# A change to a kernel

A Trainium2 kernel in Tile. Each change is traced through the code before it is run; then its result is given, and at the end why.

## The inputs

From the reference program:

~~~python
D_MODEL = 1024
BATCH = 1
SEQ = 512
DEPTH = 1
D_MIX = D_MODEL
D_LRU = D_MIX // 2
LRU_BLOCKS = 8
LRU_BLOCK = D_LRU // LRU_BLOCKS
CONV_WIDTH = 4
LRU_C = 8.0
N_HEADS = 8
N_KV_HEADS = 2
GQA_GROUP = N_HEADS // N_KV_HEADS
HEAD_DIM = (D_MIX - D_LRU) // N_HEADS
D_ATTN = N_HEADS * HEAD_DIM
WINDOW = 128
BLOCK_Q = 128
D_FF = 2816
RMS_EPS = 1e-6
D_IN = 2 * D_LRU + (N_HEADS + 2 * N_KV_HEADS) * HEAD_DIM
MASK_VALUE = -1e30
DEPTH_2 = 2
GRID_W = 64
CTX_LEN = 256
N_MIXERS = 4
D_FF_2 = -(-8 * D_MODEL // (3 * 256)) * 256
DEEPNORM_ALPHA = (2 * DEPTH_2) ** 0.25
DEEPNORM_BETA = (8 * DEPTH_2) ** -0.25
LN_EPS = 1e-5
ROPE_BASE = 10000.0
CHUNK = 64
NEG_INF = -1e30
RET_HEADS = 4
RET_DK = D_MODEL // RET_HEADS
RET_DV = 2 * RET_DK
NA_HEADS = 16
NA_DH = D_MODEL // NA_HEADS
NA_WIN_ROWS = 8
NA_WIN_COLS = 16
NA_QBLOCK_W = 16
NA_BAND_W = NA_QBLOCK_W + NA_WIN_COLS
MLA_HEADS = 16
MLA_NOPE = 64
MLA_ROPE = 32
MLA_V = 64
MLA_Q_LORA = 512
MLA_KV_LORA = 256
MLA_QBLOCK = 128
def setup_inputs(seed=0):
    out = dict(first_inputs(seed))
    for name, value in second_inputs(seed + 1).items():
        if name != "x":
            out[name + "_2"] = value
    return out
def setup_inputs(seed=0):
    import zlib
    import numpy as np
    out = dict(_drawn_inputs(seed))
    spreads = {}
    factors = {'b_rg': 23.322,
     'b_ig': 8.0,
     'ffn2_post_g': 3.373,
     'ada_b_2': 5.858,
     'ln_g_2': 2.856,
     'ln_b_2': 2.764,
     'na_rpb_2': 64.0}
    for name, (base, spread) in spreads.items():
        noise = np.random.default_rng([zlib.crc32(name.encode()), seed]).standard_normal(out[name].shape)
        drawn = base * np.exp(spread * noise) if base else spread * noise
        out[name] = __import__('jax').numpy.asarray(drawn.astype(out[name].dtype))
    for name, factor in factors.items():
        out[name] = (out[name] * factor).astype(out[name].dtype)
    return out
~~~

## The kernel

This version passes the check below. Parts that the changes do not touch are left out, as marked.

~~~python
import numpy as np
from contextlib import ExitStack
import concourse.bass as bass
import concourse.tile as tile
from concourse import mybir
from concourse.masks import make_identity
F = mybir.dt.float32
R = mybir.dt.float32r
AF = mybir.ActivationFunctionType
OP = mybir.AluOpType
AX = mybir.AxisListType
PSUM = bass.MemoryType.PSUM
P = 128
KT = 8
T = 512
TC = 256
NF = 22
RMS_EPS = 1e-6
LN_EPS = 1e-5
# ... lines 20 to 29 stand in the diff
    n = -(-nk // 4)
    per = -(-nk // n)
    return [(i, min(i + per, nk)) for i in range(0, nk, per)]
class Weights:
# ... lines 34 to 42 stand in the diff
            n = ap.shape[1]
            t = self.pool.tile([P, 512], F, tag="wr", name=f"wr{self.nd}", bufs=self.nraw)
            self.nc.sync.dma_start(out=t[:, :n], in_=ap)
            self.raw[self.nd] = t
# ... lines 47 to 72 stand in the diff
    open_pools = []
    def spool(name, **kw):
        g = tc.tile_pool(name=name, bufs=1, reuse_waits="tile", **kw)
        p = g.__enter__()
        open_pools.append(g)
        return p
# ... lines 79 to 97 stand in the diff
        slabs("win", d["w_in"][m])
    slabs("bd", d["bd"])
# ... lines 100 to 108 stand in the diff
        if h:
            slabs("ro", d["ret_o"][h - 1])
# ... lines 111 to 119 stand in the diff
    slabs("nv", d["na_v"][0])
    for p in range(8):
        if 1 <= p < 7:
            for m in range(2):
                slabs("nqk", d["na_qk"][p + 1, m])
        if p % 2 and p < 7:
            slabs("nv", d["na_v"][(p + 1) // 2])
# ... lines 127 to 134 stand in the diff
    def pmm():
        return psm.tile([P, 512], F, tag="mm", name="mm", bufs=4)
# ... lines 137 to 140 left out
    def t2(w=512):
        return base.tile([P, 512], F, tag="t2", name="t2", bufs=5)[:, :w]
    def tiny(n=8, tag="tiny", bufs=8):
        return base.tile([P, 16], F, tag=tag, name=tag, bufs=bufs)[:, :n]
# ... lines 145 to 149 left out
    mlat = base.tile([P, 2, 48], F, name="mlat")
    mctx = base.tile([P, 2, 48], F, name="mctx")
    def v(name, k=0, n=1):
        return vec[:, vcol[name] + k : vcol[name] + k + n]
    x = [base.tile([P, T], F, name=f"x{k}") for k in range(KT)]
    aH = [base.tile([P, T], R, name=f"aH{k}") for k in range(KT)]
    aL = [base.tile([P, T], R, name=f"aL{k}") for k in range(KT)]
    acc = base.tile([P, T], F, name="acc")
    acc2 = base.tile([P, T], F, name="acc2")
    accc = base.tile([P, TC], F, name="accc")
    rpre = base.tile([P, T], F, name="rpre")
    def yc(k, shape=(P, T), dt=F):
        return base.tile(list(shape), dt, tag=f"yc{k}", name=f"yc{k}")
    def mm3(ps, wh, wl, xh, xl, start, stop):
# ... lines 164 to 175 stand in the diff
    def mul(o, a, b):
        dve.tensor_tensor(out=o, in0=a, in1=b, op=OP.mult)
    def add(o, a, b, e=None):
        (e or dve).tensor_tensor(out=o, in0=a, in1=b, op=OP.add)
    def sub(o, a, b):
        dve.tensor_tensor(out=o, in0=a, in1=b, op=OP.subtract)
    def stt(o, a, s, b, op0, op1, e=None):
        (e or dve).scalar_tensor_tensor(out=o, in0=a, scalar=s, in1=b, op0=op0, op1=op1)
# ... lines 184 to 186 left out
        ps = psmall()
# ... lines 188 to 200 left out
    def adv(ch, n=1):
        for _ in range(n):
            next(ch, None)
    def finish(ch):
        for _ in ch:
            pass
    def sq_acc(a, src, first):
        if first:
            act.activation(out=a, in_=src, func=AF.Square)
        else:
# ... lines 211 to 230 stand in the diff
        yield from stat(acc2[:, cs], cs.stop - cs.start, 1024, RMS_EPS, 1.0, res)
        act.copy(rpre[:, cs], res[0])
    def no_tail(cs):
        return
        yield
    def ln_chain(z, a1, a2, oh, ol, w, scale, shift, xs, xb):
# ... lines 237 to 239 left out
        for m in range(KT):
            sub(z[m], z[m], pm[:, :w])
            sq_acc(a2, z[m], m == 0)
            if m % 2:
# ... lines 244 to 266 stand in the diff
            if chain is not None:
                adv(chain)
        if chain is not None:
            finish(chain)
        cs = HALVES[1]
        for k in range(KT):
            for ws, ps in zip(wss, pss):
                wh, wl = ws[k // 4]
                ks = slice((k % 4) * P, (k % 4 + 1) * P)
                mm3(ps[:, cs], wh[:, ks], wl[:, ks], aH[k][:, cs], aL[k][:, cs], k == 0, k == KT - 1)
        cts = []
        if ctx_ops is not None:
            if ctx_chain is not None:
                finish(ctx_chain)
            for j in range(n - ctx_n, n):
                if len(cts) % 2 == 0:
                    pc = pax()
# ... lines 284 to 293 stand in the diff
        for c, (f0, f1) in enumerate(chunks):
            hs, hc = [], []
            for f in range(f0, f1):
                gu, guc = [], []
                if ctx is not None and not pendc:
                    pc = pax()
                for i in range(2):
                    if pend:
                        gu.append(pend.pop(0))
                        if ctx is not None:
                            guc.append(pendc.pop(0))
# ... lines 305 to 319 stand in the diff
                    t = t2()
                    mul(t, g[:], rpre[:])
                    act.activation(out=s, in_=t, func=AF.Silu)
                    s2 = t2()
                    pool.tensor_tensor(out=s2, in0=s, in1=rpre[:], op=OP.mult)
                    mul(h, s2, u[:])
                else:
                    act.activation(out=s, in_=g[:], func=AF.Silu)
                    mul(h, s, u[:])
                split(hh[:], hl[:], h)
# ... lines 330 to 337 stand in the diff
                    mul(h, s, u)
                    split(hh[:], hl[:], h)
                    hc.append((hh, hl))
            nk = f1 - f0
            ns, per = len(parts(nk)), parts(nk)[0][1]
# ... lines 343 to 366 stand in the diff
    def post_evac(y, nc_last):
        def evac(m, cs, ps, c):
            if c == 0:
                act.copy(y[m][:, cs], ps)
            else:
                add(y[m][:, cs], y[m][:, cs], ps)
            if c == nc_last:
                sq_acc(acc[:, cs], y[m][:, cs], m == 0)
        return evac
# ... lines 376 to 382 left out
    def ada_work(todo):
# ... lines 384 to 389 left out
        act.activation(out=cc[:], in_=cc[:], func=AF.Silu)
        tiles = {}
# ... lines 392 to 405 stand in the diff
                        continue
                    junk = ap.tile([P, 1024], F, tag="junk", name="junk", bufs=1)
                    dve.scalar_tensor_tensor(out=junk[:], in0=t[:], scalar=1.0, in1=c[:], op0=OP.mult, op1=OP.mult, accum_out=m[:, l, i : i + 1])
# ... lines 409 to 431 stand in the diff
    y = [yc(k) for k in range(KT)]
# ... lines 433 to 442 stand in the diff
    sink = mx.tile([P, 8], F, name="sink")
    nc.scalar.dma_start(out=sink[:], in_=d["sinks"].broadcast_to([P, 8]))
    xl, _ = first_jobs("win", 4, ch)
    lam = v("lam", 0, 4)
    la = [tiny(4, "lam", 7) for _ in range(7)]
# ... lines 448 to 455 left out
    for n in (13, 11, 9, 7, 5, 3, 1):
        mul(la[4], la[4], la[3])
        dve.tensor_scalar(out=la[4], in0=la[4], scalar1=1.0 / n, scalar2=None, op0=OP.add)
    mul(la[4], la[4], la[2])
    dve.tensor_scalar(out=la[5], in0=lam, scalar1=0.0, scalar2=8.0, op0=OP.min, op1=OP.mult)
    s8 = mx.tile([P, 4], F, name="s8")
# ... lines 462 to 477 stand in the diff
    pool.memset(f32(kL[:, 0:128]), 0.0)
    vH = [mx.tile([P, 4, P], R, name=f"vH{i}") for i in range(2)]
    vL = [mx.tile([P, 4, P], R, name=f"vL{i}") for i in range(2)]
    for i in range(2):
        for t in (vH[i], vL[i]):
# ... lines 483 to 489 stand in the diff
    mul(t, ps[:], rpre[:])
    split(kH[:, 128:], kL[:, 128:], t)
    ps = win()
    vt = t2()
    mul(vt, ps[:], rpre[:])
    qH, qL = [], []
    for j in range(4):
        ps = win()
# ... lines 498 to 503 left out
        if j == 0:
# ... lines 505 to 507 left out
            pt = pt.rearrange("p (n c) -> p n c", n=4)
            for i in range(2):
# ... lines 510 to 540 stand in the diff
        t = t2()
# ... lines 542 to 552 stand in the diff
            qs, ks = slice(n * P, (n + 1) * P), slice(n * P, n * P + 256)
            for j in range(2):
# ... lines 555 to 578 left out
        for kt in kts:
            for i in range(2):
# ... lines 581 to 588 stand in the diff
                if len(pts) > 1:
                    vh, vl, h, l = pts[-2]
                    mm3(po[:], vh, vl, h[:], l[:], len(pts) == 2, False)
        vh, vl, h, l = pts[-1]
# ... lines 593 to 601 stand in the diff
    r_lru = rpre
    r_at = mx.tile([P, T], F, name="r_at")
    res = []
# ... lines 605 to 614 stand in the diff
            cha = stat(acc[:], T, 512, RMS_EPS, 1.0, res)
            adv(cha, 2)
        if m == 2:
# ... lines 618 to 641 stand in the diff
        return lambda m: tile_[:, l, 8 * i + m : 8 * i + m + 1]
    add(mlat[:, 0, 0:40], mlat[:, 0, 0:40], v("ada_b", 0, 40))
    add(mctx[:, 0, 0:40], mctx[:, 0, 0:40], v("ada_b", 0, 40))
# ... lines 645 to 659 stand in the diff
        nc.sync.dma_start(out=xcx[k][:], in_=d["ctxT"][k])
    add(mlat[:, 0, 40:48], mlat[:, 0, 40:48], v("ada_b", 40, 8))
    add(mctx[:, 0, 40:48], mctx[:, 0, 40:48], v("ada_b", 40, 8))
    add(mlat[:, 1], mlat[:, 1], v("ada_b", 48, 48))
# ... lines 664 to 680 left out
    j_l00, r_00 = joined(mlat, 0, 0, 0, 4, 3), resid(0, 0)
# ... lines 682 to 684 left out
    j_l10, r_10 = joined(mlat, 1, 0, 1, 4, 3), resid(1, 0)
    cH, cL = [], []
# ... lines 687 to 697 left out
    CS = slice(0, TC)
# ... lines 699 to 703 left out
    def res_evac(gl, gc, n_last):
        def evac(m, cs, ps, c):
            z = xcx[m][:] if cs is None else x[m][:, cs]
            g = (gc if cs is None else gl)(m)
            stt(z, ps, g, z, OP.mult, OP.add)
            if c == n_last:
                sum_acc(accc[:] if cs is None else acc[:, cs], z, m == 0)
        return evac
    def ln_lat(cs, j, r):
        return ln_chain(view(x, cs), acc[:, cs], acc2[:, cs], view(aH, cs), view(aL, cs), cs.stop - cs.start, *j, *r)
    def ln_ctx(j, r):
        return ln_chain([t[:] for t in xcx], accc[:], rpre[:, CS], cH, cL, TC, *j, *r)
    pss, cts = first_jobs("rqk", 4, ch, (cH, cL), 4, ctx_in())
    rp = spool("ret")
# ... lines 718 to 724 left out
    def ret_out(h, yH, yL, ycH, ycL):
        for m in range(8):
            ws = W.many("ro", 1)
            ps = pmm()
# ... lines 729 to 735 stand in the diff
        if h:
            pss, cts = [], []
            for m in range(4):
                ws = W.many("rqk", 2)
                ps = pmm()
                job(ps[:], ws, aH, aL, ALL)
                pss.append(ps)
# ... lines 743 to 753 stand in the diff
            p1, p2 = pss[2 * n : 2 * n + 2]
            if n == 0:
                oh = [rp.tile([P, T], R, tag=f"q{i}H", name="qH") for i in range(2)]
                ol = [rp.tile([P, T], R, tag=f"q{i}L", name="qL") for i in range(2)]
                oc = [rp.tile([P, 2, TC], R, tag=f"qc{i}", name="qc") for i in range(2)]
                hl = [(oh[i][:], ol[i][:]) for i in range(2)]
                hc = [(oc[i][:, 0], oc[i][:, 1]) for i in range(2)]
            else:
                oh = [rp.tile([P, T + TC], R, tag=f"k{i}H", name="kH") for i in range(2)]
                ol = [rp.tile([P, T + TC], R, tag=f"k{i}L", name="kL") for i in range(2)]
# ... lines 764 to 781 left out
        for k in range(KT):
            (wh, wl), = W.many("rv", 1)
            for s, ps in enumerate(pvs):
                if s < 4:
                    xh, xl_ = aH[k][:, s * P : (s + 1) * P], aL[k][:, s * P : (s + 1) * P]
# ... lines 787 to 792 stand in the diff
        dve.tensor_scalar(out=G[:], in0=g2, scalar1=0.0, scalar2=lg[:, h : h + 1], op0=OP.max, op1=OP.mult)
        dve.tensor_scalar(out=g2, in0=g2, scalar1=0.0, scalar2=nlg[:, 4 + h : 5 + h], op0=OP.min, op1=OP.mult)
        add(G[:], G[:], g2)
        act.activation(out=G[:], in_=G[:], func=AF.Exp)
        add(G[:, 384:512], G[:, 384:512], ident[:])
        C = rp.tile([P, 2, T], F, tag="C", name="C")
# ... lines 799 to 809 left out
        for s, ps in enumerate(pvs):
# ... lines 811 to 814 left out
        (ql, qc, _, _), (_, _, kh, kl) = qk
# ... lines 816 to 829 left out
        ps = scores(0, ql, T)
        for s in range(6):
            D = G[:, 384 - 128 * s : 896 - 128 * s] if s < 4 else C[:, s - 4]
# ... lines 833 to 840 left out
        yr = [rp.tile([P, T], F, tag=f"q{j // 2}{'HL'[j % 2]}", name="yr") for j in range(4)]
# ... lines 842 to 850 left out
        for i in range(2):
            act.copy(yrc[i].rearrange("p a b -> p (a b)"), pyc[i][:])
            for a in range(2):
                sq_acc(rpre[:, CS], yrc[i][:, a], i + a == 0)
# ... lines 855 to 868 stand in the diff
                act.copy(rl[:, 0], res[0])
                adv(stc, 2)
                finish(stc)
                act.copy(rl[:, 1, CS], res[1])
            hh = rp.tile([P, T], R, tag=f"v{j}H", name="yH")
            ll = rp.tile([P, T], R, tag=f"v{j}L", name="yL")
# ... lines 875 to 881 left out
            if j % 2 == 0:
                tt = [rp.tile([P, 2, TC], R, tag=f"v{4 + j // 2}{'HL'[i]}", name="ycx") for i in range(2)]
            hh, ll = tt[0][:, j % 2], tt[1][:, j % 2]
            s = t2(TC)
            act.activation(out=s, in_=ct, func=AF.Silu)
            mul(s, s, rl[:, 1, CS])
            mul(s, s, yrc[j // 2][:, j % 2])
            split(hh, ll, s)
# ... lines 890 to 918 stand in the diff
    dr = spool("dr", space=bass.MemoryType.DRAM)
    nmask = na.tile([P, 4, 32], F, name="nmask")
    nc.scalar.dma_start(out=nmask[:], in_=d["nmask"])
    evac_na = res_evac(mod(mlat, 1, 2), None, 1)
    qs, ks, kcs, vbs, vcs, os_ = {}, {}, {}, {}, {}, {}
    def q_evac(p, ps):
        t = t2()
        act.activation(out=t.rearrange("p (c r q) -> p c r q", c=4, r=8), in_=ps.rearrange("p (r c q) -> p c r q", r=8, c=4), func=AF.Copy, scale=0.125)
        hh = na.tile([P, T], R, tag="qH", name="qH", bufs=2)
# ... lines 928 to 931 left out
        hh = na.tile([P, T], R, tag="kH", name="kH", bufs=2)
# ... lines 933 to 938 left out
    def qk_jobs(p):
        for m in range(2):
            ws = W.many("nqk", 2)
# ... lines 942 to 952 stand in the diff
        ws = W.many("nv", 4)
        scr = dr.tile([T, 256], F, tag="scr", name="scr", bufs=2)
        vc = [na.tile([P, 2, 2, 192], R, tag="vc", name="vc", bufs=3) for _ in range(2)]
        for s in range(6):
# ... lines 957 to 959 left out
            for k in range(KT):
                wh, wl = ws[k // 2]
# ... lines 962 to 977 left out
            if s == 3:
                sv = scr.rearrange("(k r c) f -> k r c f", k=2, r=4, c=64)
                for i in range(2):
                    vb = na.tile([P, 8, P], F, tag="vb", name="vb", bufs=3)
                    for c in range(4):
                        for kt in range(2):
# ... lines 984 to 989 stand in the diff
        oh, ol = [os_[2 * g + i][0] for i in range(2)], [os_[2 * g + i][1] for i in range(2)]
        for m in range(8):
            if m % 2 == 0:
# ... lines 993 to 999 stand in the diff
        qh, ql = qs[p]
# ... lines 1001 to 1062 left out
        hh = na.tile([P, T], R, tag="oH", name="oH", bufs=2)
# ... lines 1064 to 1073 left out
    for p in range(8):
# ... lines 1075 to 1082 left out
        at = attend(p)
        adv(at)
        if p == 0:
            finish(v_jobs(0))
        for _ in at:
# ... lines 1088 to 1112 stand in the diff
        yield from ln_chain(view(x, cs), acc[:, cs], acc2[:, cs], None, None, cs.stop - cs.start, None, None, g11, b11)
        for k in range(KT):
            nc.sync.dma_start(out=out[k][:, cs], in_=x[k][:, cs])
    ch = ffn(ch, CH_A, False, evac_f1, last_chain)
# ... lines 1117 to 1138 left out
    I = {k: np.asarray(a) for k, a in inputs.items()}
    A = {"xT": tiles_T(I["x"][0]), "ctxT": tiles_T(I["ctx_2"][0])}
    perm = np.arange(512).reshape(2, 4, 64).transpose(1, 0, 2).reshape(-1)
    vecs, vcol, at = [], {}, 0
# ... lines 1143 to 1155 left out
        for c, (f0, f1) in enumerate(chunks):
# ... lines 1157 to 1189 left out
    na_o = [slab_rows(I["na_w_out_2"][256 * g : 256 * (g + 1)]) for g in range(4)]
# ... lines 1191 to 1210 left out
~~~

## The check

Each version is built for the chip and then run in the instruction-level simulator with its race detector on. The run must end, and the outputs must be finite and agree with the reference within bounds. A version can fail by a data race, a semaphore race, a deadlock, NaN or inf, wrong values, a read of memory that it has not written, or a refusal by the build. The simulator fills memory that was never written with NaN and refuses most reads of bytes that still belong to an earlier tile. Tile gives a tile its slot at its first write; tiles of one tag take their slots in the order in which the code first writes them, while other ready work may be reordered; a deadlock over slots is found when the kernel is built. The race detector takes semaphore waits and drains, with what follows from them, as order. Queue order serves between TensorE's matmuls and transposes, except in the row-tile case below; on another engine it does not order a compute instruction's write after an earlier compute instruction's read, whatever the distance. It also counts as data races, when nothing orders them, two engines on one PSUM bank and 32-partition quadrant, reads included; two matmuls from different row tiles of one tiling mode into one bank and quadrant; and two Pool instructions in which different Q7 cores both read or both write the same 16 partitions, the cores being counted from each operand's start partition. A wait on an engine's compute instruction covers its earlier compute instructions. Most reads of SBUF or PSUM bytes last written under another tensor's name are refused, padding included.

## Change 1, to the kernel above

~~~diff
--- before.py
+++ after.py
@@ -20,10 +20,11 @@
 ALPHA = 4 ** 0.25
 NEG = -1e30
 CH_A = ((0, 9), (9, 18), (18, 22))
-CH_B = ((0, 6), (6, 12), (12, 18), (18, 22))
+CH_B = ((0, 5), (5, 10), (10, 15), (15, 19), (19, 22))
 ALL = slice(0, T)
 HALVES = (slice(0, 256), slice(256, 512))
 BAND0 = (0, 8, 24, 32)
+STOP = None
 def f32(ap):
     return ap.bitcast(F)
 def parts(nk):
@@ -34,9 +35,9 @@
     def __init__(self, tc, pool, specs, nraw, nparts, ahead):
         self.nc, self.pool, self.specs = tc.nc, pool, specs
         self.nraw, self.nparts, self.ahead = nraw, nparts, ahead
-        self.i = self.nd = self.ns = 0
+        self.i = self.nd = self.ns = self.live = 0
         self.raw, self.parts = {}, {}
-        self.hook = None
+        self.hook = self.slot = None
     def load(self, upto):
         while self.nd < min(upto, len(self.specs)):
             ap = self.specs[self.nd][1]
@@ -47,26 +48,37 @@
             self.nd += 1
     def split(self, upto):
         while self.ns < min(upto, len(self.specs)):
-            n = self.specs[self.ns][1].shape[1]
+            tag, ap, held = self.specs[self.ns]
+            if not held and self.live == self.nparts:
+                break
+            n = ap.shape[1]
             self.load(self.ns + self.nraw)
             t = self.raw.pop(self.ns)
-            h = self.pool.tile([P, 512], R, tag="wh", name=f"wh{self.ns}", bufs=self.nparts)
-            l = self.pool.tile([P, 512], R, tag="wl", name=f"wl{self.ns}", bufs=self.nparts)
+            if held:
+                h, l = self.slot(self.ns)
+            else:
+                h = self.pool.tile([P, 512], R, tag="wh", name=f"wh{self.ns}", bufs=self.nparts)
+                l = self.pool.tile([P, 512], R, tag="wl", name=f"wl{self.ns}", bufs=self.nparts)
+                self.live += 1
             self.nc.scalar.copy(h[:, :n], t[:, :n])
-            self.nc.vector.tensor_tensor(out=l[:, :n], in0=t[:, :n], in1=f32(h[:, :n]), op=OP.subtract)
+            e = self.nc.gpsimd if self.ns % 2 and self.ns > 8 else self.nc.vector
+            e.tensor_tensor(out=l[:, :n], in0=t[:, :n], in1=f32(h[:, :n]), op=OP.subtract)
             self.parts[self.ns] = (h, l)
             self.ns += 1
-    def take(self, tag, held=0):
+    def pump(self):
+        self.split(self.i + self.ahead)
+        self.load(self.ns + self.nraw)
+    def many(self, tag, n):
         i = self.i
-        assert self.specs[i][0] == tag, (self.specs[i][0], tag)
-        self.i += 1
-        self.split(i + 1 + min(self.ahead, self.nparts - 1 - held))
-        self.load(self.ns + self.nraw)
+        assert all(self.specs[i + j][0] == tag for j in range(n)), (self.specs[i][0], tag)
+        self.split(i + n)
+        self.i += n
+        self.pump()
         if self.hook is not None:
             self.hook()
-        return self.parts.pop(i)
-    def many(self, tag, n, held=0):
-        return [self.take(tag, held + j) for j in range(n)]
+        return [self.parts.pop(i + j) for j in range(n)]
+    def done(self, n):
+        self.live -= n
 def body(tc, d, out, vcol):
     nc = tc.nc
     dve, act, pool, pe = nc.vector, nc.scalar, nc.gpsimd, nc.tensor
@@ -79,19 +91,18 @@
     def close():
         open_pools.pop().__exit__(None, None, None)
     specs = []
-    def slabs(tag, ap):
+    def slabs(tag, ap, held=False):
         for i in range(ap.shape[0]):
-            specs.append((tag, ap[i]))
-    def ffn_specs(name, chunks, passes):
+            specs.append((tag, ap[i], held))
+    def ffn_specs(name, chunks):
         for c, (f0, f1) in enumerate(chunks):
             for f in range(f0, f1):
                 slabs("gu", d[name + "_gu"][f])
-            for _ in range(passes if c == len(chunks) - 1 else 1):
-                for m in range(8):
-                    ap = d[f"{name}_dn{c}"][m]
-                    for k0, k1 in parts(f1 - f0):
-                        specs.append(("dn", ap[:, k0 * P : k1 * P]))
-    ffn_specs("f1", CH_A, 2)
+            for m in range(8):
+                ap = d[f"{name}_dn{c}"][m]
+                for k0, k1 in parts(f1 - f0):
+                    specs.append(("dn", ap[:, k0 * P : k1 * P], c == len(chunks) - 1))
+    ffn_specs("f1", CH_A)
     for m in range(4):
         slabs("win", d["w_in"][m])
     for m in range(4, 10):
@@ -100,9 +111,8 @@
     for m in range(10, 14):
         slabs("win", d["w_in"][m])
     slabs("wo", d["w_o"][:, 0])
-    slabs("wo", d["w_o"][:, 1])
-    slabs("wo", d["w_o"][:, 1])
-    ffn_specs("f2", CH_A, 2)
+    slabs("wo", d["w_o"][:, 1], True)
+    ffn_specs("f2", CH_A)
     for h in range(4):
         for m in range(4):
             slabs("rqk", d["ret_qk"][h, m])
@@ -111,9 +121,8 @@
         slabs("rv", d["ret_v"][h])
         for m in range(4):
             slabs("rg", d["ret_g"][h, m])
-    slabs("ro", d["ret_o"][3])
-    slabs("ro", d["ret_o"][3])
-    ffn_specs("g0", CH_B, 2)
+    slabs("ro", d["ret_o"][3], True)
+    ffn_specs("g0", CH_B)
     for p in range(2):
         for m in range(2):
             slabs("nqk", d["na_qk"][p, m])
@@ -127,8 +136,7 @@
         if p % 2 == 0 and p > 0:
             slabs("no", d["na_o"][p // 2 - 1])
     slabs("no", d["na_o"][3])
-    slabs("no", d["na_o"][3])
-    ffn_specs("g1", CH_A, 2)
+    ffn_specs("g1", CH_A)
     base = spool("base")
     psm = spool("psm", space=PSUM)
     W = Weights(tc, base, specs, 4, 9, 4)
@@ -164,12 +172,19 @@
         pe.matmul(ps, wh, xh, start=start, stop=False)
         pe.matmul(ps, wh, xl, start=False, stop=False)
         pe.matmul(ps, wl, xh, start=False, stop=stop)
-    def job(ps, ws, xh, xl, cs, per=4):
+    def job(ps, ws, xh, xl, cs, per=4, done=0):
         nk = len(xh)
         for k in range(nk):
             wh, wl = ws[k // per]
             ks = slice((k % per) * P, (k % per + 1) * P)
             mm3(ps, wh[:, ks], wl[:, ks], xh[k][:, cs], xl[k][:, cs], k == 0, k == nk - 1)
+        W.done(done)
+    def skewed(n, *stages):
+        for s in range(n + len(stages) - 1):
+            for i in range(len(stages) - 1, -1, -1):
+                if 0 <= s - i < n:
+                    stages[i](s - i)
+            yield
     def split(h, l, src):
         act.copy(h, src)
         dve.tensor_tensor(out=l, in0=src, in1=f32(h), op=OP.subtract)
@@ -211,20 +226,22 @@
             s = t2(a.shape[-1])
             act.activation(out=s, in_=src, func=AF.Square)
             add(a, a, s, pool)
-    def pre(m, cs, g):
-        act.activation(out=aH[m][:, cs], in_=x[m][:, cs], func=AF.Copy, scale=v(g, m))
-        stt(aL[m][:, cs], x[m][:, cs], v(g, m), f32(aH[m][:, cs]), OP.mult, OP.subtract)
-        sq_acc(acc2[:, cs], x[m][:, cs], m == 0)
+    def pre(cs, g):
+        def high(m):
+            act.activation(out=aH[m][:, cs], in_=x[m][:, cs], func=AF.Copy, scale=v(g, m))
+        def low(m):
+            stt(aL[m][:, cs], x[m][:, cs], v(g, m), f32(aH[m][:, cs]), OP.mult, OP.subtract)
+            sq_acc(acc2[:, cs], x[m][:, cs], m == 0)
+        return high, low
     def rms_chain(cs, y, gpost, factor, after, tail):
         res = []
         w = cs.stop - cs.start
         yield from stat(acc[:, cs], w, 1024, RMS_EPS, factor, res)
-        for m in range(KT):
+        def update(m):
             t = t2(w)
             stt(t, y[m][:, cs], v(gpost, m), res[0], OP.mult, OP.mult)
-            add(x[m][:, cs], x[m][:, cs], t, pool)
-            after(m, cs)
-            yield
+            add(x[m][:, cs], x[m][:, cs], t)
+        yield from skewed(KT, update, *after)
         yield from tail(cs)
     def rpre_tail(cs):
         res = []
@@ -244,23 +261,28 @@
                 yield
         res = []
         yield from stat(a2, w, 1024, LN_EPS, 1.0, res)
-        for m in range(KT):
+        tt = {}
+        def scaled(m):
             t = t2(w)
             mul(t, z[m], res[0])
             if oh is not None:
                 a = t2(w)
                 dve.tensor_scalar(out=a, in0=t, scalar1=scale(m), scalar2=shift(m), op0=OP.mult, op1=OP.add)
-                split(oh[m], ol[m], a)
+                act.copy(oh[m], a)
+                tt[m] = a
             if xs is not None:
                 act.activation(out=z[m], in_=t, func=AF.Identity, scale=xs(m), bias=xb(m))
-            yield
+        def low(m):
+            if oh is not None:
+                sub(ol[m], tt.pop(m), f32(oh[m]))
+        yield from skewed(KT, scaled, low)
     def view(ts, cs):
         return [t[:, cs] for t in ts]
     def first_jobs(tag, n, chain, ctx_ops=None, ctx_n=0, ctx_chain=None):
         wss, pss = [], []
         for j in range(n):
             ps = pmm()
-            ws = W.many(tag, 2, 2 * j)
+            ws = W.many(tag, 2)
             wss.append(ws)
             pss.append(ps)
             job(ps[:, HALVES[0]], ws, aH, aL, HALVES[0])
@@ -284,10 +306,16 @@
                 ct = pc[:, (len(cts) % 2) * 256 : (len(cts) % 2 + 1) * 256]
                 cts.append(ct)
                 job(ct, wss[j], ctx_ops[0], ctx_ops[1], slice(0, TC))
+        W.done(2 * n)
         return pss, cts
     def ffn(chain, chunks, use_r, evac, chain_of, n_first=4, ctx=None, ctx_chain=None):
-        nh = max(b - a for a, b in chunks) + 1
+        n_last = chunks[-1][1] - chunks[-1][0]
+        nh = max(max(b - a for a, b in chunks) + 1, 8 + n_last)
+        nhc = max(b - a for a, b in chunks) + 1
         fs = spool("ffn")
+        def h_slot(_=None):
+            return tuple(fs.tile([P, T], R, tag=n, name=n, bufs=nh) for n in ("hH", "hL"))
+        W.slot = h_slot
         def e2(w=512):
             return fs.tile([P, 512], F, tag="e2", name="e2", bufs=3)[:, :w]
         pend, pendc = first_jobs("gu", n_first, chain, ctx, n_first, ctx_chain)
@@ -305,15 +333,14 @@
                         continue
                     ps = pmm()
                     ws = W.many("gu", 2)
-                    job(ps[:], ws, aH, aL, ALL)
+                    job(ps[:], ws, aH, aL, ALL, done=0 if ctx is not None else 2)
                     gu.append(ps)
                     if ctx is not None:
                         ct = pc[:, i * 256 : (i + 1) * 256]
-                        job(ct, ws, ctx[0], ctx[1], slice(0, TC))
+                        job(ct, ws, ctx[0], ctx[1], slice(0, TC), done=2)
                         guc.append(ct)
                 g, u = gu
-                hh = fs.tile([P, T], R, tag="hH", name="hH", bufs=nh)
-                hl = fs.tile([P, T], R, tag="hL", name="hL", bufs=nh)
+                hh, hl = h_slot()
                 h = e2()
                 s = e2()
                 if use_r:
@@ -330,8 +357,8 @@
                 hs.append((hh, hl))
                 if ctx is not None:
                     g, u = guc
-                    hh = fs.tile([P, TC], R, tag="hcH", name="hcH", bufs=nh)
-                    hl = fs.tile([P, TC], R, tag="hcL", name="hcL", bufs=nh)
+                    hh = fs.tile([P, TC], R, tag="hcH", name="hcH", bufs=nhc)
+                    hl = fs.tile([P, TC], R, tag="hcL", name="hcL", bufs=nhc)
                     s = e2(TC)
                     act.activation(out=s, in_=g, func=AF.Silu)
                     h = e2(TC)
@@ -343,24 +370,29 @@
             H, L = [a for a, _ in hs], [a for _, a in hs]
             Hc, Lc = [a for a, _ in hc], [a for _, a in hc]
             last = c == len(chunks) - 1
-            first_chain = None
+            wss = []
+            chain1 = None
             for cs in HALVES if last else (ALL,):
                 w = cs.stop - cs.start
                 for m in range(8):
-                    ws = W.many("dn", ns)
+                    if len(wss) < 8:
+                        wss.append(W.many("dn", ns))
+                    else:
+                        W.pump()
                     ps = pmm()
-                    job(ps[:, :w], ws, H, L, cs, per)
+                    with_c = ctx is not None and cs.stop == T
+                    job(ps[:, :w], wss[m], H, L, cs, per, done=ns if not (last or with_c) else 0)
                     evac(m, cs, ps[:, :w], c)
-                    if ctx is not None and cs.stop == T:
+                    if with_c:
                         ct = pax()[:, :TC]
-                        job(ct, ws, Hc, Lc, slice(0, TC), per)
+                        job(ct, wss[m], Hc, Lc, slice(0, TC), per, done=0 if last else ns)
                         evac(m, None, ct, c)
-                    if first_chain is not None:
-                        adv(first_chain, 3)
-                if first_chain is not None:
-                    finish(first_chain)
+                    if chain1 is not None and m >= 1:
+                        adv(chain1, 1 if m < 4 else 3)
+                if chain1 is not None:
+                    finish(chain1)
                 elif last:
-                    first_chain = chain_of(cs)
+                    chain1 = chain_of(cs)
             if last:
                 close()
                 return chain_of(HALVES[1])
@@ -392,14 +424,13 @@
         def load(n):
             if n < len(todo):
                 l, i = todo[n]
-                tiles[n] = ap.tile([P, 1024], F, tag="ad", name="ad", bufs=3)
+                tiles[n] = ap.tile([P, 1024], F, tag="ad", name="ad", bufs=2)
                 nc.sync.dma_start(out=tiles[n][:], in_=d["ada"][l, i])
         def gen():
             load(0)
-            load(1)
             yield
             for n, (l, i) in enumerate(todo):
-                load(n + 2)
+                load(n + 1)
                 t = tiles.pop(n)
                 for c, m in ((cl, mlat), (cc, mctx)):
                     if m is mctx and l == 1 and i >= 16:
@@ -409,23 +440,27 @@
                     yield
         return gen()
     def hook_of(g, every):
-        n = [0]
         def hook():
-            n[0] += 1
-            if n[0] % every == 0:
+            for _ in range(every):
                 next(g, None)
         return hook
-    W.load(2)
     nc.scalar.dma_start(out=vec[:], in_=d["vec"])
+    W.load(1)
     for k in range(KT):
         nc.scalar.dma_start(out=x[k][:], in_=d["xT"][k])
+        if k % 2:
+            W.load(1 + (k + 1) // 2)
     make_identity(nc, ident[:])
     pool.memset(ones[:], 1.0)
     pool.memset(mean_w[:], 1.0 / 1024)
     pool.memset(mhalf[:], -0.5)
+    W.split(1)
+    high, low = pre(ALL, "ffn1_pre_g")
     for k in range(KT):
-        for cs in HALVES:
-            pre(k, cs, "ffn1_pre_g")
+        high(k)
+        low(k)
+        if k == 1:
+            W.split(2)
     def start_chain():
         for cs in HALVES:
             yield from rpre_tail(cs)
@@ -433,10 +468,18 @@
     todo = [(0, i) for i in range(48)] + [(1, i) for i in range(48)]
     ada = ada_work(todo[:40])
     W.hook = hook_of(ada, 2)
-    ch = ffn(start_chain(), CH_A, True, post_evac(y, 2), lambda cs: rms_chain(cs, y, "ffn1_post_g", 0.5, lambda m, cs: pre(m, cs, "mix_pre_g"), rpre_tail))
+    ch = ffn(start_chain(), CH_A, True, post_evac(y, len(CH_A) - 1), lambda cs: rms_chain(cs, y, "ffn1_post_g", 0.5, pre(cs, "mix_pre_g"), rpre_tail))
     W.hook = None
     finish(ada)
     close()
+    def dump(ts):
+        for k in range(KT):
+            nc.sync.dma_start(out=out[k], in_=ts[k][:])
+        while open_pools:
+            close()
+    if STOP == "ffn1":
+        finish(ch)
+        return dump(x)
     mx = spool("mix")
     mask = mx.tile([P, 1, 256], F, name="mask")
     nc.scalar.dma_start(out=mask[:, 0, :], in_=d["mask"])
@@ -462,16 +505,15 @@
     stt(s8[:], la[4], -16.0, la[5], OP.mult, OP.add)
     s16 = mx.tile([P, 4], F, name="s16")
     dve.tensor_scalar(out=s16[:], in0=s8[:], scalar1=2.0, scalar2=None, op0=OP.mult)
-    xc = []
+    xc, rg, ig = [[t[:, c] for c in range(4)] for t in (mx.tile([P, 4, T], F, tag=n, name=n) for n in "XRI")]
     for c in range(4):
         xp = mx.tile([P, 516], F, tag="xp", name="xp", bufs=2)
         pool.memset(xp[:, 0:4], 0.0)
         mul(xp[:, 4:516], xl[c][:], rpre[:])
-        o = mx.tile([P, T], F, name=f"xc{c}")
-        dve.tensor_scalar(out=o[:], in0=xp[:, 4:516], scalar1=v("conv_w", 12 + c), scalar2=v("conv_b", c), op0=OP.mult, op1=OP.add)
+        o = xc[c]
+        dve.tensor_scalar(out=o, in0=xp[:, 4:516], scalar1=v("conv_w", 12 + c), scalar2=v("conv_b", c), op0=OP.mult, op1=OP.add)
         for w in range(3):
-            stt(o[:], xp[:, 1 + w : 513 + w], v("conv_w", 4 * w + c), o[:], OP.mult, OP.add)
-        xc.append(o)
+            stt(o, xp[:, 1 + w : 513 + w], v("conv_w", 4 * w + c), o, OP.mult, OP.add)
     kH = mx.tile([P, 640], R, name="kH")
     kL = mx.tile([P, 640], R, name="kL")
     pool.memset(f32(kH[:, 0:128]), 0.0)
@@ -483,7 +525,7 @@
             pool.memset(f32(t[:, :, 64 * (1 - i) : 64 * (1 - i) + 64]), 0.0)
     def win():
         ps = pmm()
-        job(ps[:], W.many("win", 2), aH, aL, ALL)
+        job(ps[:], W.many("win", 2), aH, aL, ALL, done=2)
         return ps
     ps = win()
     t = t2()
@@ -510,31 +552,27 @@
                 h = slice(64 * i, 64 * i + 64)
                 split(vH[i][:, :, h], vL[i][:, :, h], pt[:, :, h])
     bd = W.many("bd", 2)
-    rg, ig = [], []
     for c in range(4):
-        h = mx.tile([P, T], R, tag="ptH", name="xcH", bufs=3)
-        l = mx.tile([P, T], R, tag="ptL", name="xcL", bufs=3)
-        split(h[:], l[:], xc[c][:])
+        h = mx.tile([P, T], R, tag="ptH", name="xcH", bufs=4)
+        l = mx.tile([P, T], R, tag="ptL", name="xcL", bufs=4)
+        split(h[:], l[:], xc[c])
         for i, (dst, b) in enumerate(((rg, "b_rg"), (ig, "b_ig"))):
             ps = pmm()
             ks = slice(c * P, (c + 1) * P)
             mm3(ps[:], bd[i][0][:, ks], bd[i][1][:, ks], h[:], l[:], True, True)
-            o = mx.tile([P, T], F, name=f"{b}{c}")
-            act.activation(out=o[:], in_=ps[:], func=AF.Sigmoid, bias=v(b, c))
-            dst.append(o)
-    gates = []
-    mults = []
+            act.activation(out=dst[c], in_=ps[:], func=AF.Sigmoid, bias=v(b, c))
+    W.done(2)
     for c in range(4):
         th, a2 = t2(), t2()
-        act.activation(out=th, in_=rg[c][:], func=AF.Tanh, scale=s8[:, c : c + 1])
-        act.activation(out=a2, in_=rg[c][:], func=AF.Exp, scale=s16[:, c : c + 1])
-        mul(ig[c][:], ig[c][:], xc[c][:])
-        stt(xc[c][:], a2, 1.0, th, OP.add, OP.mult)
-        act.activation(out=rg[c][:], in_=rg[c][:], func=AF.Exp, scale=s8[:, c : c + 1])
+        act.activation(out=th, in_=rg[c], func=AF.Tanh, scale=s8[:, c : c + 1])
+        act.activation(out=a2, in_=rg[c], func=AF.Exp, scale=s16[:, c : c + 1])
+        mul(ig[c], ig[c], xc[c])
+        stt(xc[c], a2, 1.0, th, OP.add, OP.mult)
+        act.activation(out=rg[c], in_=rg[c], func=AF.Exp, scale=s8[:, c : c + 1])
     for c in range(4):
-        act.activation(out=xc[c][:], in_=xc[c][:], func=AF.Sqrt, scale=-1.0)
-        mul(ig[c][:], ig[c][:], xc[c][:])
-        dve.tensor_tensor_scan(out=xc[c][:], data0=rg[c][:], data1=ig[c][:], initial=0.0, op0=OP.mult, op1=OP.add)
+        act.activation(out=xc[c], in_=xc[c], func=AF.Sqrt, scale=-1.0)
+        mul(ig[c], ig[c], xc[c])
+        dve.tensor_tensor_scan(out=xc[c], data0=rg[c], data1=ig[c], initial=0.0, op0=OP.mult, op1=OP.add)
     yl = xc
     for c in range(4):
         ps = win()
@@ -542,11 +580,13 @@
         mul(t, ps[:], rpre[:])
         g = t2()
         act.activation(out=g, in_=t, func=AF.Gelu_apprx_tanh)
-        mul(yl[c][:], yl[c][:], g)
-        sq_acc(acc2[:], yl[c][:], c == 0)
-    y = [None] * KT
-    S = mx.tile([P, 8, 256], F, name="S")
-    yat = mx.tile([P, 4, T], F, name="yat")
+        mul(yl[c], yl[c], g)
+        sq_acc(acc2[:], yl[c], c == 0)
+    for c in range(4):
+        act.activation(out=aH[c][:], in_=yl[c], func=AF.Copy, scale=v("g_lru_out", c))
+        stt(aL[c][:], yl[c], v("g_lru_out", c), f32(aH[c][:]), OP.mult, OP.subtract)
+    S = mx.tile([P, 4, T], F, tag="R", name="S").rearrange("p a (b c) -> p (a b) c", b=2)
+    yat = mx.tile([P, 4, T], F, tag="I", name="yat")
     for n in range(4):
         for jp in range(2):
             pp = [pmm().rearrange("p (j s) -> p j s", j=2) for _ in range(2)]
@@ -581,8 +621,8 @@
                 pt = pax()
                 for j in range(4):
                     pe.transpose(pt[:, j * P : (j + 1) * P], S[:, 4 * i + j, kt * P : (kt + 1) * P], ident[:])
-                h = mx.tile([P, T], R, tag="ptH", name="ptH", bufs=3)
-                l = mx.tile([P, T], R, tag="ptL", name="ptL", bufs=3)
+                h = mx.tile([P, T], R, tag="ptH", name="ptH", bufs=4)
+                l = mx.tile([P, T], R, tag="ptL", name="ptL", bufs=4)
                 split(h[:], l[:], pt[:])
                 b = n - 1 + kt
                 pts.append((vH[i][:, b], vL[i][:, b], h, l))
@@ -593,9 +633,6 @@
         mm3(po[:], vh, vl, h[:], l[:], False, True)
         act.copy(yat[:, :, n * P : (n + 1) * P], po.rearrange("p (j q) -> p j q", j=4))
     for c in range(4):
-        act.activation(out=aH[c][:], in_=yl[c][:], func=AF.Copy, scale=v("g_lru_out", c))
-        stt(aL[c][:], yl[c][:], v("g_lru_out", c), f32(aH[c][:]), OP.mult, OP.subtract)
-    for c in range(4):
         act.activation(out=aH[4 + c][:], in_=yat[:, c], func=AF.Copy, scale=v("g_attn_out", c))
         stt(aL[4 + c][:], yat[:, c], v("g_attn_out", c), f32(aH[4 + c][:]), OP.mult, OP.subtract)
         sq_acc(acc[:], yat[:, c], c == 0)
@@ -605,10 +642,13 @@
     chl = stat(acc2[:], T, 512, RMS_EPS, 1.0, res)
     adv(chl, 2)
     y = [yc(k) for k in range(KT)]
-    pss = []
+    big = [mx.tile([P, 4, T], R, tag=n, name="wo" + n) for n in "RX"]
+    slots = [(t[:, 2 * i], t[:, 2 * i + 1]) for t in big for i in range(2)]
+    slots += [tuple(mx.tile([P, T], R, tag=n, name=n, bufs=4) for n in ("ptH", "ptL")) for _ in range(4)]
+    W.slot = lambda _: slots.pop(0)
     for m in range(8):
         ps = pmm()
-        job(ps[:], W.many("wo", 1), aH[:4], aL[:4], ALL)
+        job(ps[:], W.many("wo", 1), aH[:4], aL[:4], ALL, done=1)
         if m == 0:
             finish(chl)
             act.copy(r_lru[:], res[0])
@@ -618,24 +658,32 @@
             finish(cha)
             act.copy(r_at[:], res[1])
         mul(y[m][:], ps[:], r_lru[:])
-    first_chain = None
-    mix_chain = lambda cs: rms_chain(cs, y, "mix_post_g", 1.0, lambda m, cs: pre(m, cs, "ffn2_pre_g"), rpre_tail)
+    chain1 = None
+    mix_chain = lambda cs: rms_chain(cs, y, "mix_post_g", 1.0, pre(cs, "ffn2_pre_g"), rpre_tail)
+    wss = []
     for cs in HALVES:
         for m in range(8):
+            if len(wss) < 8:
+                wss += W.many("wo", 1)
+            else:
+                W.pump()
             ps = pmm()
-            job(ps[:, :256], W.many("wo", 1), aH[4:], aL[4:], cs)
+            job(ps[:, :256], wss[m : m + 1], aH[4:], aL[4:], cs)
             t = t2(256)
             mul(t, ps[:, :256], r_at[:, cs])
             add(y[m][:, cs], y[m][:, cs], t, pool)
             sq_acc(acc[:, cs], y[m][:, cs], m == 0)
-            if first_chain is not None:
-                adv(first_chain, 3)
-        if first_chain is None:
-            first_chain = mix_chain(cs)
+            if chain1 is not None and m >= 1:
+                adv(chain1, 1 if m < 4 else 3)
+        if chain1 is None:
+            chain1 = mix_chain(cs)
         else:
-            finish(first_chain)
+            finish(chain1)
     close()
     ch = mix_chain(HALVES[1])
+    if STOP == "mix":
+        finish(ch)
+        return dump(x)
     ada = ada_work(todo[40:])
     W.hook = hook_of(ada, 2)
     def mod(tile_, l, i):
@@ -645,15 +693,25 @@
     for t in (mlat, mctx):
         dve.tensor_scalar(out=t[:, 0, 8:16], in0=t[:, 0, 8:16], scalar1=1.0, scalar2=None, op0=OP.add)
         dve.tensor_scalar(out=t[:, 0, 32:40], in0=t[:, 0, 32:40], scalar1=1.0, scalar2=None, op0=OP.add)
-    def modulate_in(m, cs):
-        a = t2(cs.stop - cs.start)
-        dve.tensor_scalar(out=a, in0=x[m][:, cs], scalar1=mod(mlat, 0, 1)(m), scalar2=mod(mlat, 0, 0)(m), op0=OP.mult, op1=OP.add)
-        split(aH[m][:, cs], aL[m][:, cs], a)
-        act.activation(out=x[m][:, cs], in_=x[m][:, cs], func=AF.Copy, scale=ALPHA)
-    ch = ffn(ch, CH_A, True, post_evac(y, 2), lambda cs: rms_chain(cs, y, "ffn2_post_g", 0.5, modulate_in, no_tail))
+    def modulate_in(cs):
+        tt = {}
+        def high(m):
+            a = tt[m] = t2(cs.stop - cs.start)
+            dve.tensor_scalar(out=a, in0=x[m][:, cs], scalar1=mod(mlat, 0, 1)(m), scalar2=mod(mlat, 0, 0)(m), op0=OP.mult, op1=OP.add)
+            act.copy(aH[m][:, cs], a)
+            act.activation(out=x[m][:, cs], in_=x[m][:, cs], func=AF.Copy, scale=ALPHA)
+        def low(m):
+            sub(aL[m][:, cs], tt.pop(m), f32(aH[m][:, cs]))
+        return high, low
+    if STOP == "ffn2":
+        modulate_in = lambda cs: ()
+    ch = ffn(ch, CH_A, True, post_evac(y, len(CH_A) - 1), lambda cs: rms_chain(cs, y, "ffn2_post_g", 0.5, modulate_in(cs), no_tail))
     W.hook = None
     finish(ada)
     close()
+    if STOP == "ffn2":
+        finish(ch)
+        return dump(x)
     l0 = spool("l0")
     xcx = [l0.tile([P, TC], F, name=f"xc{k}") for k in range(KT)]
     for k in range(KT):
@@ -729,7 +787,7 @@
             job(ps[:], ws, yH, yL, ALL)
             evac_mix(m, ALL, ps[:], 0)
             ct = pax()[:, :TC]
-            job(ct, ws, ycH, ycL, CS)
+            job(ct, ws, ycH, ycL, CS, done=1)
             evac_mix(m, None, ct, 0)
     prev = None
     for h in range(4):
@@ -743,11 +801,9 @@
                 if m % 2 == 0:
                     pc = pax()
                 ct = pc[:, (m % 2) * TC : (m % 2 + 1) * TC]
-                job(ct, ws, cH, cL, CS)
+                job(ct, ws, cH, cL, CS, done=2)
                 cts.append(ct)
-                if m == 1:
-                    q_ps = pss[:2], cts[:2]
-        rope = rp.tile([P, 2, T], F, tag="rope", name="rope")
+        rope = rp.tile([P, 2, T], F, tag="C", name="rope")
         nc.sync.dma_start(out=rope[:], in_=d["rope"])
         qk = []
         for n in range(2):
@@ -787,6 +843,7 @@
                 else:
                     xh, xl_ = cH[k][:, (s - 4) * P : (s - 3) * P], cL[k][:, (s - 4) * P : (s - 3) * P]
                 mm3(ps[:], xh, xl_, wh[:], wl[:], k == 0, k == KT - 1)
+            W.done(1)
         G = rp.tile([P, 896], F, tag="G", name="G")
         g2 = rp.tile([P, 2, T], F, tag="C", name="g2").rearrange("p a b -> p (a b)")[:, :896]
         nc.sync.dma_start(out=g2, in_=d["dist"])
@@ -855,14 +912,14 @@
         res = []
         st = stat(acc2[:], T, 512, RMS_EPS, 1.0, res)
         stc = stat(rpre[:, CS], TC, 512, RMS_EPS, 1.0, res)
-        rl = rp.tile([P, 2, T], F, tag="rope", name="rl")
+        rl = rp.tile([P, 2, T], F, tag="C", name="rl")
         yH, yL, ycH, ycL = [], [], [], []
         for j in range(4):
             ws = W.many("rg", 2)
             ps = pmm()
             job(ps[:], ws, aH, aL, ALL)
             ct = pax()[:, :TC]
-            job(ct, ws, cH, cL, CS)
+            job(ct, ws, cH, cL, CS, done=2)
             if j == 0:
                 adv(st, 2)
                 finish(st)
@@ -890,29 +947,57 @@
             ycH.append(hh)
             ycL.append(ll)
         prev = (yH, yL, ycH, ycL)
+        if h == 2:
+            def slot(n):
+                i = n - first_o
+                if i < 2:
+                    return tuple(rp.tile([P, T + TC], R, tag=f"k{i}{c}", name="wo") for c in "HL")
+                if i < 4:
+                    return tuple(rp.tile([P, T], R, tag=f"att{c}", name="wo", bufs=2) for c in "HL")
+                if i < 6:
+                    return tuple(rp.tile([P, T], R, tag=f"q{i - 4}{c}", name="wo") for c in "HL")
+                if i == 6:
+                    t = rp.tile([P, 2, T], R, tag="C", name="wo")
+                    return t[:, 0], t[:, 1]
+                return tuple(rp.tile([P, 2, TC], R, tag=f"qc{i}", name="wo").rearrange("p a b -> p (a b)") for i in range(2))
+            first_o = [n for n, x_ in enumerate(specs) if x_[0] == "ro"][-8]
+            W.slot = slot
     yH, yL, ycH, ycL = prev
-    first_chain = None
+    chain1 = None
+    wss = []
     for cs in HALVES:
         for m in range(8):
-            ws = W.many("ro", 1)
+            if len(wss) < 8:
+                wss += W.many("ro", 1)
+            else:
+                W.pump()
             ps = pmm()
-            job(ps[:, :256], ws, yH, yL, cs)
+            job(ps[:, :256], wss[m : m + 1], yH, yL, cs)
             evac_mix(m, cs, ps[:, :256], 1)
-            if first_chain is not None:
+            if chain1 is not None:
                 ct = pax()[:, :TC]
-                job(ct, ws, ycH, ycL, CS)
+                job(ct, wss[m : m + 1], ycH, ycL, CS)
                 evac_mix(m, None, ct, 1)
-                adv(first_chain, 3)
-        if first_chain is None:
-            first_chain = ln_lat(cs, j_l00, r_00)
+                if m >= 1:
+                    adv(chain1, 1 if m < 4 else 3)
+        if chain1 is None:
+            chain1 = ln_lat(cs, j_l00, r_00)
         else:
-            finish(first_chain)
+            finish(chain1)
     close()
     ch = ln_lat(HALVES[1], j_l00, r_00)
     chc = ln_ctx(j_c00, r_00)
+    if STOP == "mixl0":
+        finish(ch)
+        finish(chc)
+        return dump(x)
     evac_f0 = res_evac(mod(mlat, 0, 5), mod(mctx, 0, 5), len(CH_B) - 1)
     ch = ffn(ch, CH_B, False, evac_f0, lambda cs: ln_lat(cs, j_l01, r_01), 4, (cH, cL), chc)
     chc = ln_ctx(j_c01, (None, None))
+    if STOP == "l0":
+        finish(ch)
+        finish(chc)
+        return dump(x)
     pss, cts = first_jobs("nqk", 4, ch, (cH, cL), 4, chc)
     close()
     na = spool("na")
@@ -942,11 +1027,12 @@
             ps = pmm()
             job(ps[:], ws, aH, aL, ALL)
             if m == 0:
+                W.done(2)
                 q_evac(p, ps[:])
                 yield
             else:
                 ct = pax()[:, :TC]
-                job(ct, ws, cH, cL, CS)
+                job(ct, ws, cH, cL, CS, done=2)
                 k_evac(p, ps[:], ct)
                 yield
     def v_jobs(g):
@@ -984,6 +1070,7 @@
                             nc.sync.dma_start(out=vb[:, 2 * c + kt], in_=sv[kt, :, BAND0[c] : BAND0[c] + 32, i * P : (i + 1) * P])
                     vbs[2 * g + i] = vb
             yield
+        W.done(4)
         for i in range(2):
             vcs[2 * g + i] = vc[i]
     def out_jobs(g):
@@ -993,7 +1080,7 @@
                 w, = W.many("no", 1)
             o = (m % 2) * 256
             ps = pmm()
-            job(ps[:], [(w[0][:, o : o + 256], w[1][:, o : o + 256])], oh, ol, ALL)
+            job(ps[:], [(w[0][:, o : o + 256], w[1][:, o : o + 256])], oh, ol, ALL, done=m % 2)
             evac_na(m, ALL, ps[:], 0)
             yield
     def attend(p):
@@ -1088,25 +1175,32 @@
             adv(bg)
         finish(bg)
     oh, ol = [os_[6 + i][0] for i in range(2)], [os_[6 + i][1] for i in range(2)]
-    first_chain = None
+    chain1 = None
+    wss = []
     for cs in HALVES:
         for m in range(8):
-            if m % 2 == 0:
-                w, = W.many("no", 1)
+            if m % 2 == 0 and len(wss) < 4:
+                wss += W.many("no", 1)
+            else:
+                W.pump()
+            w = wss[m // 2]
             o = (m % 2) * 256
             ps = pmm()
-            job(ps[:, :256], [(w[0][:, o : o + 256], w[1][:, o : o + 256])], oh, ol, cs)
+            job(ps[:, :256], [(w[0][:, o : o + 256], w[1][:, o : o + 256])], oh, ol, cs, done=m % 2 if cs.stop == T else 0)
             evac_na(m, cs, ps[:, :256], 1)
-            if first_chain is not None:
-                adv(first_chain, 3)
-        if first_chain is None:
-            first_chain = ln_lat(cs, j_l10, r_10)
+            if chain1 is not None and m >= 1:
+                adv(chain1, 1 if m < 4 else 3)
+        if chain1 is None:
+            chain1 = ln_lat(cs, j_l10, r_10)
         else:
-            finish(first_chain)
+            finish(chain1)
     close()
     close()
     ch = ln_lat(HALVES[1], j_l10, r_10)
-    evac_f1 = res_evac(mod(mlat, 1, 5), None, 2)
+    if STOP == "mixl1":
+        finish(ch)
+        return dump(x)
+    evac_f1 = res_evac(mod(mlat, 1, 5), None, len(CH_A) - 1)
     g11 = lambda m: v("ln_g", 24, 8)[:, m : m + 1]
     b11 = lambda m: v("ln_b", 24, 8)[:, m : m + 1]
     def last_chain(cs):
~~~

### Trace

1. The hunks in order.
- `CH_B` becomes five chunks.
- `Weights` gains `live`, `slot`, `pump` and `done`. Odd slabs after 8 put their low part on gpsimd (tags `wr`, `wh`, `wl`).
- The last-chunk `dn`, second `wo`, last `ro` and last `no` are listed once. All but `no` are `held`.
- `job` gains `done`, and `skewed` is new. `pre`, `rms_chain`, `ln_chain` and `modulate_in` become staged (`t2`, `aH`, `aL`, `acc2`).
- `ffn` shares `hH`/`hL` with held slabs. `ad` has 2 buffers. Startup loads and splits move.
- In mix, `X`, `R`, `I` hold xc, rg, ig. S, yat and held `wo` reuse tags, and `ptH`/`ptL` get 4 buffers.
- In retention, `rope` and `rl` move to tag `C`, and `slot(n)` places `ro`.
- In `na`, `done` calls are added and the last `no` slabs are kept. The STOP branches are dead, since `STOP = None`.

2. Startup. `W.load(1 + (k + 1) // 2)` gives load(2), (3), (4), (5) at k = 1, 3, 5, 7, but `wr` has `nraw` = 4. Does the fifth DMA deadlock? It needs raw 0's slot, whose readers are the copy and subtract of the later `W.split(1)`. Those readers need raw 0 and `wh`/`wl` slot 0, all available, and nothing from raw 4. The x loads on the scalar queue do not wait on raw 4 either. Ready work on other engines may pass an unready first write, so the copy and subtract go ahead, raw 0 is released and raw 4 follows. There is no cycle, though this is the one load written before its releasing reader.

3. Live count in `first_jobs`, `nparts` 9, `ahead` 4. At j=0 two slabs are taken and the count is 6. At j=1 it is 8. At j=2 the pump stops at 9. At j=3, `split(i + n)` needs eight slabs and nine exist, so `parts.pop` finds them. `W.done(2 * n)` then leaves 1.

4. Counts in `ffn`. Without ctx a gu job gives back 2. With ctx the first gives 0 and the ctx job gives 2. A non-last `dn` gives `ns` once, either at the main job or at the ctx job. Last-chunk slabs are held and never counted, so 0 is right. `parts(9)` gives 3 pieces of 3, and 3 + 4 ahead = 7. `parts(5)` gives pieces of 3 and 2 with `per` = 3, so k=3,4 use slab 1. `parts(4)` and `parts(3)` give one slab, hence eight held.

5. Slots of `hH`/`hL`. CH_A: `nh` = max(10, 12) = 12. In the last chunk the writes come as h18, h19, h20 around dn0 to dn3 (two split at each gu call of f=21), then h21, then dn4 to dn7: 4 + 8 = 12. Could one wait on a tile read later? The previous nine h tiles are last read by chunk 1's `dn` jobs, already written, and twelve fit together. CH_B: `nh` = max(6, 11) = 11 against 3 + 8 = 11. The second half reads `wss[m]` from tiles nothing reuses before `close()`.

6. Space. CH_A: `hH`/`hL` go from 10 to 12 pairs, +8 KiB, and `ad` returns 4 KiB, so +4 KiB. CH_B: main pairs 7 to 11, +16 KiB, and ctx pairs 7 to 6, -2 KiB, so +14 KiB, with the ada pool closed there. Printed tiles for ffn1: x, aH, aL, yc 64 KiB; acc, acc2, accc, rpre 7; t2 10; wr 8; wh/wl 36; hH/hL 48; e2 6; ad and junk 12; in all 191 KiB, plus left-out cc, cl and constants. The Trainium skill, page "SBUF — State Buffer", leaves about 208 KiB. The full total cannot be formed, so this stays a small risk.

7. Mix tags. R: rg is last read by the scan of c=3, then S, whose last reads are the transposes of n=3, then the wo tile. I: ig's last read is the same scan, then yat. X: yl is last read by the moved `aH[c]`/`aL[c]` lines, then wo. Does the move overwrite `aH` while `win` needs it? All four gate `win()` jobs are written above it, and q, k and v jobs earlier, so the write waits for those matmuls. Attention's printed lines do not read aH. `W.slot` is set before the first `wo` take. The last `win` pumps four ahead, which are unheld first-half slabs. Four half-tile pairs and four pt pairs make eight, popped in order. Each half is written 512 wide before its matmul, under the wo tile's name.

8. Retention tag `C`. The writes in order are rope, g2, C, rl, next rope. Rope's use precedes g2's DMA as placed in the code, and C is read in the s loop before rl is written at j=0. rl is read through j=3 and only `rl[:, 1, CS]` of the second half is written and read. No later reader of an older tile appears in the printed lines.

9. `slot(n)` for ro. It is set at the end of h=2, and held slabs are first reached in h=3 at rg j=2 (two) and j=3 (two more), taking k0, k1 and two att pairs. Is yr (tags q0, q1) overwritten while the rg loop still needs it? Slabs 4 and 5 are split only at the first ro takes, after j=3. C and qc come as slabs 6 and 7, after rl and `yrc` reads. Widths are 768, 512, 512 and 2 x 256, all holding 512. The att lines are left out.

10. `na`. v_jobs has 4 live plus 4 ahead = 8, then `W.done(4)`. out_jobs gives back one per odd m. The last four `no` slabs stay live with 4 gu ahead: 8, and `m % 2 if cs.stop == T` returns four. Slab release remains first in, first out.

11. Gpsimd subtract. Operands t, h, l are all SBUF starting at partition 0, so each Q7 core keeps to its own partitions and PSUM is not involved. `self.parts` is read by matmul after a tracked wait. Every other slab still uses vector.

12. Staged chains. `skewed` runs low(s-2), high(s-1), update(s), so x[m] is updated a step before `high(m)`, and aH written a step before `low(m)`. In `modulate_in`, can t2's five buffers run out? `a` lives from high(m) to low(m) in the next step. Between them lie one t and one evac square, three at most. In `ln_chain`, `a` crosses one yield the same way, with the t tiles already read. acc2's first write stays with m = 0. In `high`, `a`'s read of x precedes the ALPHA scaling.

13. ada. `load(n + 1)` takes the second `ad` slot while item n-1's reads are already written. `finish(ada)` precedes every use of the modulation columns from 40 on.

14. Weighing: no fault is found. The riskiest new access is the fifth `wr` DMA, closed by `W.split(1)`, whose copy and subtract depend on nothing of that load. Next are the held slabs in `hH`, closed by `8 + n_last`. Remaining doubt is the space total and the left-out att lines. The forecast is that the build succeeds and the values agree.

Verdict before the run: it passes the check (chance of passing: 77 in 100).

### Result

The version passed the check.

## Why change 1 passed

A near version deadlocked:

~~~text
DeadlockException: Deadlock detected!
Tile wo_14666 (needed by I-14668, InstTensorTensor from kernel.py::65) is waiting for a slot of tag 'q1L' of pool 'ret' (bufs=1); all of that tag's slots are held by yr_14341.
Tile wr461_14669 (needed by I-14670, InstDMACopy from kernel.py::46) is waiting for a slot of tag 'wr' of pool 'base' (bufs=4); all of that tag's slots are held by wr457_14515, wr458_14585, wr459_14591, wr460_14663.
If the tiles on a line above must be live at the same time, raise bufs= for their tag or give some of them another tag.
  line 1301, in kernel: with tile.TileContext(nc) as tc:
~~~

From that version to this one:

~~~diff
--- before.py
+++ after.py
@@ -441,8 +441,6 @@
         return gen()
     def hook_of(g, every):
-        n = [0]
         def hook():
-            n[0] += 1
-            if n[0] % every == 0:
+            for _ in range(every):
                 next(g, None)
         return hook
@@ -956,7 +954,7 @@
                     return tuple(rp.tile([P, T + TC], R, tag=f"k{i}{c}", name="wo") for c in "HL")
                 if i < 4:
-                    return tuple(rp.tile([P, T], R, tag=f"q{i - 2}{c}", name="wo") for c in "HL")
+                    return tuple(rp.tile([P, T], R, tag=f"att{c}", name="wo", bufs=2) for c in "HL")
                 if i < 6:
-                    return tuple(rp.tile([P, T], R, tag=f"att{c}", name="wo", bufs=2) for c in "HL")
+                    return tuple(rp.tile([P, T], R, tag=f"q{i - 4}{c}", name="wo") for c in "HL")
                 if i == 6:
                     t = rp.tile([P, 2, T], R, tag="C", name="wo")
~~~

The tightest place is where the held `ro` slabs reuse retention tags while h=3 is still running. With four `rg` pairs and `ahead` 4, the pump reaches `ro` slabs 0 and 1 at j=2. It reaches slabs 2 and 3 inside `W.many("rg", 2)` at j=3, before that trip's printed output code.

The near version gave slabs 2 and 3 `tag=f"q{i - 2}{c}"`, that is q0H to q1L. The `yr` tiles occupy those same tags with one slot each, and `yr[3]` is the q1L tile. Its j=3 use is likely in the left-out part of the loop, after that split.

The message names this pair: `wo_14666` waits for q1L, held by `yr_14341`. `wr461_14669` waits as well. It follows from `self.load(self.ns + self.nraw)`, because the blocked subtract keeps its raw tile. Why the scheduler could not run the `yr` reader first is not shown.

Here slabs 2 and 3 take `tag=f"att{c}"` with `bufs=2`. The q tags go to slabs 4 and 5, split at the first two `ro` takes, after the `rg` loop. The deciding rule is that a tile's slot stays held until the tile's last use, together with the code's write order where an engine has to issue its instructions in that order. `W.hook` is None by then, so the hook edit likely plays no part; it alone was not run.

On a chip. No chip run of this version is shown, and a pass in the simulator leaves that open.

The trace in hindsight. The forecast was right. Step 9 decided it: it asked whether `yr` is overwritten while the `rg` loop needs it, and closed that with slabs 4 and 5 coming only at the first `ro` takes. The near run shows the question was the real one.

Recounted: 191 KiB in step 6, 12 and 11 pairs in step 5, and 9 then 1 live slabs in step 3 all hold.

The pass settles the open space total and the fifth `wr` load for the build. Step 9 rested on left-out `att` lines. The `yrc` reads are printed inside the `rg` loop, but the tag of `yrc` is not. Step 14 ranked the `wr` load and `hH` as riskiest and named the retention tags only through the left-out `att` lines, not the q tags.

To carry over. When prefetched weights reuse single-slot tags, count how far the prefetch runs ahead and check, for each slab, that the old tile's last read is written before that slab's split. Slabs reached early are safest in tags whose old tile's last read is already written.
